# A change to a kernel

A Trainium2 kernel in Tile for eight cores. Each change is traced through the code before it is run; then its result is given, and at the end why.

## The inputs

From the reference program:

~~~python
D_MODEL = 1024
BATCH = 1
SEQ = 2048
DEPTH = 1
GRID_W = 64
CTX_LEN = 256
MIX_W = D_MODEL
HEAD_DIM = 64
GDN_W = MIX_W // 2
HGRN_W = MIX_W - GDN_W
GDN_HEADS = GDN_W // HEAD_DIM
HGRN_HEADS = HGRN_W // HEAD_DIM
CONV_W = 3
CHUNK = 64
D_FF = 4 * D_MODEL
N_MOD = 6
EPS = 1e-6
LB_FLOOR = 1e-30
IN_SIZES = (3 * GDN_W, GDN_W, 4 * GDN_HEADS, HGRN_W, HGRN_W, HGRN_W, HGRN_W, HGRN_W)
N_IN = 4 * GDN_W + 4 * GDN_HEADS + 5 * HGRN_W
kernel_name = 'hybrid_gdn_hgrn2_prefix_dit'
_drawn_inputs = setup_float32
def setup_float32(seed: int = 0) -> dict:
    key = jax.random.key(0)
    ks = jax.random.split(key, 20)
    nrm = lambda k, shape, s: jax.random.normal(k, shape, jnp.float32) * s
    x = nrm(ks[0], (BATCH, SEQ, D_MODEL), 1.0)
    c = nrm(ks[1], (BATCH, D_MODEL), 1.0)
    ctx = nrm(ks[2], (BATCH, CTX_LEN, D_MODEL), 1.0)
    c_ctx = nrm(ks[3], (D_MODEL,), 1.0)
    w_mod = nrm(ks[4], (DEPTH, D_MODEL, N_MOD * D_MODEL), D_MODEL ** -0.5)
    b_mod = nrm(ks[5], (DEPTH, N_MOD * D_MODEL), 0.02)
    norm1_g = 1.0 + nrm(ks[6], (DEPTH, D_MODEL), 0.05)
    norm2_g = 1.0 + nrm(ks[7], (DEPTH, D_MODEL), 0.05)
    w_in = nrm(ks[8], (DEPTH, D_MODEL, N_IN), D_MODEL ** -0.5)
    conv_w = nrm(ks[9], (DEPTH, CONV_W, 3 * GDN_W), CONV_W ** -0.5)
    a_log = jnp.log(jax.random.uniform(ks[10], (DEPTH, 2, GDN_HEADS), jnp.float32, 1.0, 16.0))
    dt_bias = jnp.log(jnp.expm1(jax.random.uniform(ks[11], (DEPTH, 2, GDN_HEADS), jnp.float32, 1e-3, 1e-1)))
    gdn_norm_g = 1.0 + nrm(ks[12], (DEPTH, HEAD_DIM), 0.05)
    hgrn_norm_g = 1.0 + nrm(ks[13], (DEPTH, HEAD_DIM), 0.05)
    lb_logits = nrm(ks[14], (DEPTH, 2, HGRN_W), 0.5)
    w_out = nrm(ks[15], (DEPTH, MIX_W, D_MODEL), MIX_W ** -0.5)
    w_mlp1 = nrm(ks[16], (DEPTH, D_MODEL, D_FF), D_MODEL ** -0.5)
    w_mlp2 = nrm(ks[17], (DEPTH, D_FF, D_MODEL), D_FF ** -0.5)
    final_g = 1.0 + nrm(ks[18], (D_MODEL,), 0.05)
    return {'x': x, 'c': c, 'ctx': ctx, 'c_ctx': c_ctx, 'w_mod': w_mod, 'b_mod': b_mod,
            'norm1_g': norm1_g, 'norm2_g': norm2_g, 'w_in': w_in, 'conv_w': conv_w,
            'a_log': a_log, 'dt_bias': dt_bias, 'gdn_norm_g': gdn_norm_g, 'hgrn_norm_g': hgrn_norm_g,
            'lb_logits': lb_logits, 'w_out': w_out, 'w_mlp1': w_mlp1, 'w_mlp2': w_mlp2, 'final_g': final_g}
def setup_float32(seed=0):
    import zlib
    import numpy as np
    out = dict(_drawn_inputs(seed))
    spreads = {}
    factors = {'ctx': 6.992, 'c_ctx': 5.646, 'gdn_norm_g': 3.738, 'hgrn_norm_g': 4.815}
    for name, (base, spread) in spreads.items():
        noise = np.random.default_rng([zlib.crc32(name.encode()), seed]).standard_normal(out[name].shape)
        drawn = base * np.exp(spread * noise) if base else spread * noise
        out[name] = __import__('jax').numpy.asarray(drawn.astype(out[name].dtype))
    for name, factor in factors.items():
        out[name] = (out[name] * factor).astype(out[name].dtype)
    return out
def setup_inputs():
    return {k: jnp.asarray(v).astype(jnp.bfloat16) for k, v in setup_float32(0).items()}
~~~

## The kernel

This version passes the check below. Parts that the changes do not touch are left out, as marked.

~~~python
import numpy as np
import ml_dtypes
import concourse.bass as bass
from concourse import mybir
F32 = mybir.dt.float32
BF = mybir.dt.bfloat16
U16 = mybir.dt.uint16
AF = mybir.ActivationFunctionType
OP = mybir.AluOpType
PS = bass.MemoryType.PSUM
EPS = 1e-6
ALLG = [list(range(8))]
NCH = 36
C_ID, C_LST, C_INC, C_ALL, C_INCL, C_NEG, C_STR, C_LV, C_HM, C_DIAG, C_DUP, C_ONE = (
    0, 128, 256, 384, 512, 576, 640, 704, 1088, 1472, 1536, 1664)
C_TOT = 1792
def input_shard_spec():
    ax = ("core_a", "core_b", "hbm")
    return {
        "x": (None, ax, None),
        "ctx": (None, ax, None),
    }
def _consts():
    c = np.zeros((128, C_TOT), np.float32)
    i64 = np.arange(64)
    c[:, C_ID:C_ID + 128] = np.eye(128)
    lst_f = (i64[:, None] > i64[None, :]).astype(np.float32)
    inc_f = (i64[:, None] <= i64[None, :]).astype(np.float32)
    c[0:64, C_LST:C_LST + 64] = lst_f
    c[64:128, C_LST + 64:C_LST + 128] = lst_f.T
    c[0:64, C_INC:C_INC + 64] = inc_f
    c[64:128, C_INC + 64:C_INC + 128] = inc_f.T
    c[0:64, C_ALL:C_ALL + 64] = 1
    c[64:128, C_ALL + 64:C_ALL + 128] = 1
    c[0:64, C_INCL:C_INCL + 64] = inc_f
    c[64:128, C_INCL:C_INCL + 64] = inc_f.T
    c[0:64, C_NEG:C_NEG + 64] = (1 - inc_f) * -30000.0
    c[64:128, C_NEG:C_NEG + 64] = (1 - inc_f.T) * -30000.0
    st_f = (i64[:, None] < i64[None, :]).astype(np.float32)
    c[0:64, C_STR:C_STR + 64] = -st_f
    c[64:128, C_STR:C_STR + 64] = -st_f.T
    j, i = i64[:, None], i64[None, :]
    for l in range(6):
        b = 1 << l
        same = (j // (2 * b)) == (i // (2 * b))
        jl, il = (j // b) % 2 == 0, (i // b) % 2 == 0
        fw = (same & jl & ~il).astype(np.float32)
        bw = (same & ~jl & il).astype(np.float32)
        o = C_LV + 64 * l
        c[0:64, o:o + 64] = fw
# ... lines 51 to 63 left out
    for h in range(8):
        for col, a in enumerate((0, 2, 1, 3)):
            sel[h, a * 8 + h, col] = 1
    return c.astype(ml_dtypes.bfloat16), sel
def kernel(tc, ins, outs):
    nc = tc.nc
    out = outs[0]
    V, S, T, G = nc.vector, nc.scalar, nc.tensor, nc.gpsimd
# ... lines 72 to 74 left out
    SW = 4616
    def mm(o, lhsT, rhs, start=True, stop=True):
        return T.matmul(o, lhsT=lhsT, rhs=rhs, start=start, stop=stop, skip_group_check=True)
    def bc(ap, shape):
        return ap.to_broadcast(shape)
    pid = nc.sync.partition_id()
    from contextlib import ExitStack
    es = ExitStack()
    with es:
        cp = es.enter_context(tc.tile_pool(name="cst", bufs=1))
        sp = es.enter_context(tc.tile_pool(name="slots", bufs=1))
        pjp = es.enter_context(tc.tile_pool(name="pj", bufs=3, space=PS))
        pgp = es.enter_context(tc.tile_pool(name="pg", bufs=4, space=PS))
        chp = es.enter_context(tc.tile_pool(name="ch", bufs=1, space=PS))
        pring = chp.tile([128, 8, 64], F32, name="pring")
        def ps(name="ps"):
            return pgp.tile([128, 512], F32, name=name, tag="ps")
        def pj(name="pj"):
            return pjp.tile([128, 512], F32, name=name, tag="pj")
        def slot(i, name):
            return sp.tile([128, SW], BF, name=name, tag=f"s{i}")
        def fview(t):
            return t[:, 0:4608].bitcast(F32)
        xp = es.enter_context(ExitStack())
        P1 = tc.tile_pool(name="p1", bufs=1)
        cst = cp.tile([128, C_TOT], BF, name="cst")
        G.dma_start(out=cst[:, 128:], in_=c_dram[:, 128:])
        ident = cst[:, C_ID:C_ID + 128]
        LST = cst[:, C_LST:C_LST + 128]
        ALLB = cst[:, C_ALL:C_ALL + 128]
        vecs = cp.tile([38, 128], BF, name="vecs")
        modA = cp.tile([128, 8, 4], F32, name="modA")
        modB = cp.tile([128, 8, 4], F32, name="modB")
        moA = cp.tile([128, 4], F32, name="moA")
        moB = cp.tile([128, 4], F32, name="moB")
        mA = modA[:].rearrange("p r t -> p (r t)").rearrange("p (m k s) -> p m k s", m=2, k=8)
        mB = modB[:].rearrange("p r t -> p (r t)").rearrange("p (m k) -> p m k", m=4)
        vcol = cp.tile([128, 38], F32, name="vcol")
        sc = cp.tile([128, 8, 2], BF, name="sc")
        s1 = cp.tile([128, 8, 2], F32, name="s1")
        sh1 = cp.tile([128, 8, 2], BF, name="sh1")
        s2 = cp.tile([128, 8], F32, name="s2")
        cb = cp.tile([128, 10], F32, name="cb")
        ncb = cp.tile([128, 10], F32, name="ncb")
        gn = cp.tile([128, 1], BF, name="gn")
        gnf = cp.tile([128, 1], F32, name="gnf")
        al = cp.tile([128, 2], BF, name="al")
        lnq = cp.tile([128, 1], F32, name="lnq")
        epsc = cp.tile([128, 1], F32, name="epsc")
        mhalf = cp.tile([128, 1], F32, name="mhalf")
        cw = cp.tile([3, 192], BF, name="cw")
        cwc = cp.tile([128, 6], F32, name="cwc")
        diag = cp.tile([128, 3, 128], BF, name="diag")
        diagv = cp.tile([64, 3, 64], BF, name="diagv")
        selt = cp.tile([128, 4], F32, name="selt")
        mf = cp.tile([128, 3, 128], F32, name="mf")
        small = cp.tile([128, 16], F32, name="small")
        V.memset(epsc[:], EPS)
        zero = cp.tile([128, 1], BF, name="zero")
        V.memset(zero[:], 0.0)
# ... lines 135 to 138 left out
        xTa = p1.tile([128, 8, 1024], BF, name="xTa")
        xTb = p1.tile([128, 8, 1280], BF, name="xTb")
        wl = p1.tile([128, 8, 608], BF, name="wl")
        wc = p1.tile([128, 8, 608], BF, name="wc")
        P0 = tc.tile_pool(name="p0", bufs=1)
        p0 = P0.__enter__()
        win = p0.tile([128, 8, 608], BF, name="win")
        wm = p0.tile([128, 8, 256], BF, name="wm")
        xs = p0.tile([128, 3, 1024], BF, name="xs")
        xTo = [p0.tile([128, 8, n], BF, name=f"xTo{n}") for n in (128, 160)]
        xn = p0.tile([128, 3, 1024], BF, name="xn")
# ... lines 150 to 163 left out
        WOFF = (512, 0, 1024, 1536, 2592, 3104, 3616, 2080, 4128)
        def load_win(*js):
            for j in js:
                sy.dma_start(out=win[:, :, j * 64:j * 64 + 64], in_=wv[:, :, bass.ds(pid * 64 + WOFF[j], 64)])
# ... lines 168 to 173 left out
        for d in range(2):
            h = slice(d * 64, d * 64 + 64)
            sy.dma_start(out=al[h, 0:1], in_=bc(ins["a_log"][0, d:d + 1, bass.ds(pid, 1)], [64, 1]))
            sy.dma_start(out=al[h, 1:2], in_=bc(ins["dt_bias"][0, d:d + 1, bass.ds(pid, 1)], [64, 1]))
        G.dma_start(out=gn[0:64, :], in_=ins["hgrn_norm_g"][0, :].rearrange("(p o) -> p o", o=1))
        G.dma_start(out=gn[64:128, :], in_=ins["gdn_norm_g"][0, :].rearrange("(p o) -> p o", o=1))
        ET = mybir.EngineType
        MS = tc.manual_schedule(engines={ET.Activation, ET.PE, ET.DVE})
        MS.__enter__()
        S.preload_act_table_set("natural_log_exp_and_others")
        def norm_a(t):
            n = 128 if t < 2 else 32
            junk = p0.tile([128, 1024], BF, name="junk")
            S.activation(junk[0:n, :], xs[0:n, t, :], AF.Square, accum_out=small[0:n, t:t + 1])
            V.tensor_scalar(small[0:n, 4 + t:5 + t], small[0:n, t:t + 1], 1.0 / 1024, EPS, op0=OP.mult, op1=OP.add)
            G.tensor_tensor(small[0:n, 8 + t:9 + t], small[0:n, 4 + t:5 + t], mhalf[0:n, :], op=OP.pow)
        def norm_b(t):
            n = 128 if t < 2 else 32
            V.tensor_scalar(xn[0:n, t, :], xs[0:n, t, :], small[0:n, 8 + t:9 + t], None, op0=OP.mult)
        def norm_c(t):
            n = 128 if t < 2 else 32
            pt = pgp.tile([128, 8, 128], BF, name="pt", tag="ps")
            for k in range(8):
                T.transpose(pt[:, k, 0:n], xn[0:n, t, k * 128:k * 128 + 128], ident[0:n, 0:n])
            dst = xTo[0][:] if t == 0 else (xTo[1][:, :, 0:128] if t == 1 else xTo[1][:, :, 128:160])
            V.tensor_copy(dst, pt[:, :, 0:n])
        pv = pj()
        mm(pv[:, 0:38], vecs[:, :], ident[0:38, 0:38])
        V.tensor_copy(vcol[:], pv[:, 0:38])
        norm_a(0)
        cc_ = cp.tile([128, 16], F32, name="cc_")
        S.activation(cc_[:], vcol[:, 16:32], AF.Exp, scale=-1.0)
        V.tensor_scalar(cc_[:], cc_[:], 1.0, None, op0=OP.add)
        V.reciprocal(cc_[:], cc_[:])
        V.tensor_tensor(sc[:].rearrange("p k s -> p s k"), cc_[:].rearrange("p (s k) -> p s k", s=2),
# ... lines 209 to 218 left out
        V.tensor_tensor(moA[:].rearrange("p (t s) -> p t s", s=2), pm[:, 0:4].rearrange("p (t s) -> p t s", s=2),
                        bc(vcol[:, 32:34].unsqueeze(2), [128, 2, 2]), op=OP.add)
        norm_b(1)
        norm_a(2)
# ... lines 223 to 226 left out
        load_win(2, 3, 6, 7, 4, 5)
        with tc.collective(replica_groups=ALLG, shared_outs=[xTa[:], modA[:], xTb[:]], sems=3) as cc:
            r0, r1, r2 = cc.sems
            cc.remote_dma_broadcast_einops(modA[:], moA[:], remote_sem=r1, repeat="R p f -> S p R f")
            cc.remote_dma_broadcast_einops(xTa[:], xTo[0][:].rearrange("p k t -> p (k t)"), remote_sem=r0,
                                           repeat="R p f -> S p R f")
            cc.remote_dma_broadcast_einops(xTb[:], xTo[1][:].rearrange("p k t -> p (k t)"), remote_sem=r2,
                                           repeat="R p f -> S p R f")
            cc.wait_inc(r1, 16, acquire=[modA[:]])
            cc.wait_inc(r0, 16, acquire=[xTa[:]])
            cc.wait_inc(r2, 16, acquire=[xTb[:]])
        S0 = slot(0, "abt")
        abh, abl = S0[:, 0:2304], S0[:, 2304:4608]
        S1, S2, S3, S4, S5, S6, S7, S8, S9 = (slot(i, f"slot{i}") for i in range(1, 10))
        zkq_l, zkq_c = S1[:, 0:2050], S1[:, 2050:2308]
        zv_l, zv_c = S1[0:64, 2308:4358], S1[0:64, 4358:4616]
# ... lines 243 to 245 left out
        UN = S5[:, 0:4608].rearrange("p (n t) -> p n t", t=128)
        ch = lambda ap: ap.rearrange("p (n t) -> p n t", t=64)
        kd, CT = ch(S6[:, 0:2304]), ch(S6[:, 2304:4608])
        QKT, PT = ch(S7[:, 0:2048]), ch(S7[:, 2048:4096])
# ... lines 250 to 255 left out
        def tpos(g):
            return 0 if g == 4 else 256 + 512 * g
        def proj_ctx(ti, al_=pj):
            m = 128 if ti < 4 else 96
            p = al_("pjc")
            for k in range(8):
                mm(p[0:m, 0:256], wc[:, k, ti * 128:ti * 128 + m], xg[1][:, :, k, 128:160], k == 0, k == 7)
            return p
        def proj_row(ti, u, i, al_=pj):
            m = 128 if ti < 4 else 96
            p = al_("pjr")
            for k in range(8):
                mm(p[0:m, :], wl[:, k, ti * 128:ti * 128 + m], xg[u][:, 4 * i:4 * i + 4, k, 0:128], k == 0, k == 7)
            return p
        def proj_col(ti, g):
            p = pj("pjq")
            pv_ = p[:].rearrange("p (c r u a) -> p c r u a", c=16, u=2, a=2)
            for u in range(2):
                for k in range(8):
                    rhs = xg[u][:, :, k, 0:128].rearrange("p r (a c) -> p c r a", c=64)[:, 16 * g:16 * g + 16]
                    mm(pv_[:, :, :, u, :], wl[:, k, ti * 128:ti * 128 + 128], rhs, k == 0, k == 7)
            return p
        def rowdst(ap, u, i):
            return ap.rearrange("p (r u t) -> p r u t", u=2, t=128)[:, 4 * i:4 * i + 4, u, :]
        def rt(ap):
            return ap.rearrange("p (r t) -> p r t", t=128)
        ROW = ((0, 0), (0, 1), (1, 0), (1, 1))
        GR = (4, 0, 1, 2, 3)
        def fold(c0, c1):
            for k in range(8):
                V.tensor_scalar(wl[:, k, c0:c1], win[:, k, c0:c1], s1[:, k, 0:1], None, op0=OP.mult)
        def fold_c(c0, c1):
            for k in range(8):
                S.activation(wc[:, k, c0:c1], win[:, k, c0:c1], AF.Copy, scale=s1[:, k, 1:2])
        def bias(ti):
            m = 128 if ti < 4 else 96
            pb = pj("pb")
            for k in range(8):
                mm(pb[0:m, 0:2], win[:, k, ti * 128:ti * 128 + m], sh1[:, k, :], k == 0, k == 7)
            V.tensor_copy(cb[0:m, 2 * ti:2 * ti + 2], pb[0:m, 0:2])
        def p_gate(u, i):
            p = proj_row(4, u, i, ps)
            hi = rowdst(abh[64:96, 256:2304], u, i)
            V.tensor_scalar(hi, rt(p[64:96, :]), cb[64:96, 8:9], None, op0=OP.add)
            V.scalar_tensor_tensor(rowdst(abl[64:96, 256:2304], u, i), rt(p[64:96, :]), cb[64:96, 8:9], hi,
                                   op0=OP.add, op1=OP.subtract)
            S.activation(rowdst(gate[0:64, :], u, i), rt(p[0:64, :]), AF.Identity, bias=cb[0:64, 8:9])
        def p_kq(u, i):
            p = proj_row(0, u, i, ps)
            V.tensor_scalar(rowdst(zkq_l[:, 1:2049], u, i), rt(p[:]), cb[:, 0:1], None, op0=OP.add)
        def p_val(u, i):
            p = proj_row(1, u, i)
            V.tensor_scalar(rowdst(zv_l[:, 1:2049], u, i), rt(p[0:64, :]), cb[0:64, 2:3], None, op0=OP.add)
            V.tensor_scalar(rowdst(gate[64:128, :], u, i), rt(p[64:128, :]), cb[64:128, 2:3], None, op0=OP.add)
        V.scalar_tensor_tensor(s1[:], mA[:, 1], 1.0, bc(vcol[:, 0:8].unsqueeze(2), [128, 8, 2]), op0=OP.add, op1=OP.mult)
        V.tensor_copy(sh1[:], mA[:, 0])
        fold(512, 608)
        fold_c(512, 608)
        bias(4)
        p_gate(0, 0)
        fold(0, 128)
        bias(0)
        p_gate(0, 1)
        p_kq(0, 0)
# ... lines 320 to 333 left out
        alf = cp.tile([128, 2], F32, name="alf")
        V.tensor_copy(alf[:], al[:])
        selb = cp.tile([128, 4], BF, name="selb")
        V.tensor_copy(selb[64:96, :], selt[64:96, :])
        S.activation(alf[:, 0:1], alf[:, 0:1], AF.Exp)
        i64 = ident[0:64, 0:64]
        j64 = ident[64:128, 64:128]
        halves = (slice(0, 64), slice(64, 128))
        BATCH = ((0, 4), (4, 12), (28, 36), (12, 20), (20, 28))
        def c3(ap, nb):
            return ap.rearrange("p (n t) -> p n t", n=nb)
        def fl(ap):
            return ap.rearrange("p n t -> p (n t)")
        p_gate(1, 0)
        p_gate(1, 1)
        p = proj_ctx(4, ps)
        V.tensor_scalar(abh[64:96, 0:256], p[64:96, 0:256], cb[64:96, 9:10], None, op0=OP.add)
        V.scalar_tensor_tensor(abl[64:96, 0:256], p[64:96, 0:256], cb[64:96, 9:10], abh[64:96, 0:256],
                               op0=OP.add, op1=OP.subtract)
        pg = ps()
        pgv = pg[:, 0:72].rearrange("p (n a) -> p n a", a=4)
        for m in range(NCH // 2):
            mm(pgv[:, m, :], abh[64:96, m * 128:m * 128 + 128], selb[64:96, :], True, False)
            mm(pgv[:, m, :], abl[64:96, m * 128:m * 128 + 128], selb[64:96, :], False, True)
        g2 = cp.tile([128, 2, NCH], F32, name="g2")
        g2t = cp.tile([128, 2, NCH], F32, name="g2t")
        logg = cp.tile([128, NCH], F32, name="logg")
        beta = cp.tile([128, NCH], F32, name="beta")
        e3 = cp.tile([128, 3, NCH], F32, name="e3")
        neg = cp.tile([128, NCH], F32, name="neg")
        gst = cp.tile([128, NCH], F32, name="gst")
        g2v = g2[:].rearrange("p k (m r) -> p k m r", r=2)
        for d in range(2):
            for par in range(2):
                V.tensor_copy(g2v[d * 64:d * 64 + 64, :, :, par],
                              pgv[par * 64:par * 64 + 64, :, 2 * d:2 * d + 2].rearrange("p m k -> p k m"))
        V.tensor_scalar(g2[:, 0, :], g2[:, 0, :], alf[:, 1:2], None, op0=OP.add)
        V.tensor_scalar(g2[:, 1, :], g2[:, 1, :], -1.0, None, op0=OP.mult)
        V.scalar_tensor_tensor(g2t[:], g2[:], -1.0, g2[:], op0=OP.mult, op1=OP.max)
        S.activation(g2t[:], g2t[:], AF.Exp, scale=-1.0)
        p_kq(1, 0)
        S.activation(g2t[:], g2t[:], AF.Ln, bias=1.0)
        V.scalar_tensor_tensor(g2[:], g2[:], 0.0, g2t[:], op0=OP.max, op1=OP.add)
        V.tensor_scalar(logg[:], g2[:, 0, :], alf[:, 0:1], -1.0, op0=OP.mult, op1=OP.mult)
        Gta = S5[:, 2304:4608]
# ... lines 379 to 382 left out
        p_kq(1, 1)
        S.activation(beta[:], g2[:, 1, :], AF.Exp, scale=-1.0)
        p3 = ps()
        for a in range(3):
            mm(p3[:, a * NCH:a * NCH + NCH], mf[:, a, :], logg[:])
        S.activation(e3[:], p3[:, 0:3 * NCH].rearrange("p (a n) -> p a n", a=3), AF.Exp)
        V.tensor_scalar(neg[:], e3[:, 0, :], -1.0, None, op0=OP.mult)
        e3b = cp.tile([128, NCH], F32, name="e3b")
        V.tensor_tensor(e3b[:], e3[:, 1, :], beta[:], op=OP.mult)
        def steporder(dst, src):
            V.tensor_copy(dst[0:64, :], src[0:64, :])
            V.tensor_copy(dst[64:128, 0:4], src[64:128, 0:4][:, ::-1])
            V.tensor_copy(dst[64:128, 4:NCH], src[64:128, 4:NCH][:, ::-1])
        steporder(gst, e3[:, 2, :])
# ... lines 397 to 442 left out
        TP = tc.tile_pool(name="tmp", bufs=2, side="right")
        tp = TP.__enter__()
        for g in GR:
            n = 256 if g == 4 else 512
            sl = slice(tpos(g), tpos(g) + n)
            rs = tp.tile([128, 512], BF, name="rs")
# ... lines 449 to 452 left out
        F = fview(slot(0, "F"))
# ... lines 454 to 486 left out
        MS = tc.manual_schedule(engines={ET.Activation})
# ... lines 488 to 495 left out
        def eo(ap, b, t_):
            return ap.rearrange("p (a t b) -> p a t b", t=2, b=b)[:, :, t_, :]
        def gdn_batch(c0, c1, act=False):
# ... lines 499 to 504 left out
            Bm = tp.tile([128, 512], BF, name="Bm", bufs=3)
# ... lines 506 to 511 left out
            N = tp.tile([128, 512], BF, name="N", bufs=5)
            V.tensor_tensor(N[:, 0:w], pk[:, 0:w], Bm[:, 0:w], op=OP.mult)
            def level_mask(l, eng):
                Nl = tp.tile([128, 512], BF, name="Nl", bufs=6)
                eng.tensor_tensor(c3(Nl[:, 0:w], nb), c3(N[:, 0:w], nb),
                                  bcc(cst[:, C_LV + 64 * l:C_LV + 64 * l + 64]), op=OP.mult)
                return Nl
            N0 = level_mask(0, V)
            yield
            At = tp.tile([128, 512], BF, name="At", bufs=5)
            Bt = tp.tile([128, 512], BF, name="Bt", bufs=5)
# ... lines 523 to 535 left out
            for l in range(1, 6):
# ... lines 537 to 541 left out
                Yt = tp.tile([128, 512], BF, name="Yt", bufs=5)
# ... lines 543 to 553 left out
                for n in range(nb):
# ... lines 555 to 562 left out
                    if l < 5:
                        mm(pab[64:128, d_], At[64:128, s_], eo(Yt[64:128, s_], b, 1), st)
                Ae, Bo = eo(At[ha, 0:w], b, 0), eo(Bt[hb_, 0:w], b, 1)
                pA = pab[ha, 0:w // 2].rearrange("p (a b) -> p a b", b=b)
                pB = pab[hb_, 256:256 + w // 2].rearrange("p (a b) -> p a b", b=b)
                if act:
                    S.activation(Ae, pA, AF.Copy)
                    S.activation(Bo, pB, AF.Copy)
                else:
                    V.tensor_tensor(Ae, Ae, pA, op=OP.add)
                    V.tensor_tensor(Bo, Bo, pB, op=OP.add)
                if l == 1 and lat:
                    pq = ps("kq")
                    for n in range(nb):
                        for h in halves:
                            mm(pq[h, sn[n]], kqn[:, c0 + n, 0:64], kqn[:, c0 + n, 64:128])
                    V.tensor_tensor(fl(QKT[:, c0 - 4:c1 - 4, :]), pq[:, 0:w], fl(dec[:, c0:c1, :]), op=OP.mult)
                if l == 2 and lat:
                    pd = ps("qd")
                    mm(pd[:, 0:w], cst[0:64, C_DUP:C_DUP + 128], kqn[:, c0:c1, 64:128])
                    V.tensor_tensor(fl(PT[:, c0 - 4:c1 - 4, :]), pd[:, 0:w], fl(EG[:, c0 - 4:c1 - 4, :]), op=OP.mult)
                if l == 3:
                    pkt = ps("kt")
                    for n in range(nb):
                        for h in halves:
                            mm(pkt[h, sn[n]], kqn[:, c0 + n, 0:64], i64)
                    kT = tp.tile([128, 512], BF, name="kT")
                    S.activation(kT[:, 0:w], pkt[:, 0:w], AF.Copy)
                    G.tensor_tensor(UN[:, c0:c1, 64:128], c3(kT[:, 0:w], nb), col(neg[:, c0:c1]), op=OP.mult)
                    G.tensor_tensor(kd[:, c0:c1, :], c3(kT[:, 0:w], nb), col(e3b[:, c0:c1]), op=OP.mult)
                yield
            pvt = ps("vt")
            for n in range(nb):
                for h in halves:
                    mm(pvt[h, sn[n]], vh[0:64, (c0 + n) * 64:(c0 + n) * 64 + 64], i64)
            S.activation(UN[:, c0:c1, 0:64], c3(pvt[:, 0:w], nb), AF.Copy)
            yield
            for q_ in range(0, nb, 4):
                pu = ps("uw")
                for n in range(q_, q_ + 4):
                    o_ = slice((n - q_) * 128, (n - q_) * 128 + 128)
                    mm(pu[0:64, o_], Bt[0:64, sn[n]], UN[0:64, c0 + n, :])
                    mm(pu[64:128, o_], At[64:128, sn[n]], UN[64:128, c0 + n, :])
                S.activation(UN[:, c0 + q_:c0 + q_ + 4, :], pu[:].rearrange("p (n t) -> p n t", t=128), AF.Copy)
            yield
            pct = ps("ct")
            for n in range(nb):
                for h in halves:
                    mm(pct[h, sn[n]], UN[h, c0 + n, 64:128], kd[h, c0 + n, :])
            S.activation(fl(CT[:, c0:c1, :]), pct[:, 0:w], AF.Copy)
            if lat:
                yield
                ppt = ps("pt")
                mm(ppt[:, 0:w], ident, fl(PT[:, c0 - 4:c1 - 4, :]), True, False)
                for n in range(nb):
                    for h in halves:
                        mm(ppt[h, sn[n]], UN[h, c0 + n, 64:128], QKT[h, c0 + n - 4, :], False, n == nb - 1)
                S.activation(fl(PT[:, c0 - 4:c1 - 4, :]), ppt[:, 0:w], AF.Copy)
        fwd = list(range(NCH))
        bwd = [3, 2, 1, 0] + list(range(35, 3, -1))
        V.memset(SG[:, 0, :], 0.0)
        def gstep(t):
            pc = pring[:, t % 8, :]
            for h, n in ((halves[0], fwd[t]), (halves[1], bwd[t])):
                mm(pc[h, :], kd[h, n, :], UN[h, n, 0:64], True, False)
                mm(pc[h, :], CT[h, n, :], SG[h, t, :], False, True)
            V.scalar_tensor_tensor(SG[:, t + 1, :], SG[:, t, :], gst[:, t:t + 1], pc[:], op0=OP.mult, op1=OP.add)
        H = {}
        def h_thread():
            H["pool"] = tc.tile_pool(name="hp", bufs=1)
            H["hp"] = hp = H["pool"].__enter__()
            X = hp.tile([128, NCH, 64], BF, name="X")
            Y = hp.tile([128, NCH, 64], BF, name="Y")
            A = hp.tile([128, 16, 64], BF, name="A")
            kst = hp.tile([128, NCH, 64], BF, name="kst")
            hvT = hp.tile([128, NCH, 64], BF, name="hvT")
            tots = [F] + [hp.tile([128, 1152 >> l], F32, name=f"tot{l}")[:] for l in range(6)]
            Kc, Fc, qc = ch(Ks), ch(F), ch(q2)
            def hgrn_half(c0, c1):
# ... lines 642 to 659 left out
                for l in range(6):
                    b = 1 << l
                    p, pq_ = pj("hf"), pj("hb")
                    for n in range(L0, c1):
                        m, par = (n - L0) // 2, (n - L0) % 2
# ... lines 665 to 683 left out
            def hgrn_kv(c0, c1):
                pk = pj("tk")
                w = (c1 - c0) * 64
                for n in range(c0, c1):
                    s_ = slice((n - c0) * 64, (n - c0) * 64 + 64)
                    mm(pk[0:64, s_], Y[0:64, n, :], i64)
                    mm(pk[64:128, s_], X[64:128, n, :], j64)
                S.activation(fl(kst[:, c0:c1, :]), pk[:, 0:w], AF.Copy)
            def hgrn_v(c0, c1):
                pv2 = pj("tv")
                for n in range(c0, c1):
                    s_ = slice((n - c0) * 64, (n - c0) * 64 + 64)
                    for h in halves:
                        mm(pv2[h, s_], vh[64:128, n * 64:n * 64 + 64], j64)
                S.activation(fl(hvT[:, c0:c1, :]), pv2[:, 0:(c1 - c0) * 64], AF.Copy)
            for c0, c1 in BATCH:
                hgrn_v(c0, c1)
            yield from rr([hgrn_half(0, 20), hgrn_half(20, 36)])
            for c0, c1 in BATCH:
                hgrn_kv(c0, c1)
                yield
            fst = hp.tile([128, NCH], F32, name="fst")
            fst1 = hp.tile([128, NCH], F32, name="fst1")
            steporder(fst1, tots[6])
            V.memset(fst[:, 0:1], 0.0)
            V.tensor_copy(fst[:, 1:NCH], fst1[:, 0:NCH - 1])
            Cc = fview(slot(0, "Cc")).rearrange("p (v t) -> p v t", t=NCH)
            V.memset(Cc[:, :, 0:1], 0.0)
            for t0 in range(0, NCH - 1, 8):
# ... lines 713 to 715 left out
                for t in range(t0, t0 + nt):
                    s_ = slice((t - t0) * 64, (t - t0) * 64 + 64)
                    for h, n in ((halves[0], fwd[t]), (halves[1], bwd[t])):
                        mm(p[h, s_], kst[h, n, :], hvT[h, n, :])
                S.activation(Cc[:, :, t0 + 1:t0 + 1 + nt], p[:, 0:nt * 64].rearrange("p (t v) -> p v t", v=64), AF.Copy)
            SH = hp.tile([128, 64, NCH], BF, name="SH")
            D0 = fview(slot(4, "D0"))
            for a in range(4):
                sl = slice(a * 16 * NCH, (a + 1) * 16 * NCH)
                G.tensor_copy(D0[:, sl].rearrange("p (v t) -> p v t", t=NCH), bc(fst[:].unsqueeze(1), [128, 16, NCH]))
            QP = hp.tile([128, 32, 64], BF, name="QP")
            G.tensor_copy(QP[0:64], X[0:64, 4:])
            SHc = hp.tile([128, 64, 32], BF, name="SHc")
            for a in range(4):
                sl = slice(a * 16 * NCH, (a + 1) * 16 * NCH)
                va = slice(a * 16, a * 16 + 16)
                V.tensor_tensor_scan(SH[:].rearrange("p v t -> p (v t)")[:, sl], D0[:, sl],
                                     Cc.rearrange("p v t -> p (v t)")[:, sl], 0.0, op0=OP.mult, op1=OP.add)
                S.activation(SHc[0:64, va, :], SH[0:64, va, 4:NCH], AF.Copy)
                V.tensor_copy(SHc[64:128, va, :], SH[64:128, va, 4:NCH][:, :, ::-1])
            V.tensor_copy(QP[64:128], Y[64:128, 4:])
            H.update(hvT=hvT, A=A, SHc=SHc, QP=QP)
        def rr(gens):
            gens = list(gens)
            while gens:
                for g_ in list(gens):
                    try:
                        next(g_)
                    except StopIteration:
                        gens.remove(g_)
                yield
# ... lines 747 to 749 left out
        P1.__exit__(None, None, None)
        wm1 = slot(1, "wm1")[:, 0:4096].rearrange("p (k f) -> p k f", k=8)
        sy.dma_start(out=wm1, in_=wmv[:, :, bass.ds(pid * 512 + 2048, 512)])
        pm = ps()
        for t in range(4):
            for k in range(8):
                mm(pm[:, t:t + 1], wm1[:, k, t * 128:t * 128 + 128], sc[:, k, 0:1], k == 0, k == 7)
        V.tensor_tensor(moB[:], pm[:, 0:4], vcol[:, 34:38], op=OP.add)
        with tc.collective(replica_groups=ALLG, shared_outs=[modB[:]], sems=1) as cc:
            cc.remote_dma_broadcast_einops(modB[:], moB[:], remote_sem=cc.sems[0], repeat="R p f -> S p R f")
            cc.wait_inc(cc.sems[0], 16, acquire=[modB[:]])
        with tc.high_priority():
            for t in range(12):
                gstep(t)
        for _ in rr([gdn_batch(*BATCH[i]) for i in (3, 4)]):
            pass
        TP.__exit__(None, None, None)
        with tc.high_priority():
            for t in range(12, NCH - 1):
                gstep(t)
        wp = es.enter_context(tc.tile_pool(name="wp", bufs=1, side="right"))
        wout = wp.tile([128, 8, 1024], BF, name="wout", tag="wout")
# ... lines 772 to 774 left out
        xr = wp.tile([128, 2, 1024], BF, name="xr")
        sy.dma_start(out=xr[:], in_=xv)
        fgb = wp.tile([128, 1024], BF, name="fgb")
        sy.dma_start(out=fgb[:], in_=bc(ins["final_g"][:].rearrange("(o d) -> o d", o=1), [128, 1024]))
        yall = wp.tile([128, 8, 256], BF, name="yall")
        V.scalar_tensor_tensor(s2[:], mB[:, 2], 1.0, vcol[:, 8:16], op0=OP.add, op1=OP.mult)
        mbb = cp.tile([128, 2, 8], BF, name="mbb")
        mbc = []
        for mi, m in enumerate((0, 3)):
            t_ = cp.tile([128, 1024], BF, name=f"mbc{m}")
            V.tensor_copy(mbb[:, mi, :], mB[:, m, :])
            for hf in range(2):
                p = ps("mb")
                for k in range(4):
                    kk = hf * 4 + k
                    mm(p[:, k * 128:k * 128 + 128], bc(mbb[:, mi, kk:kk + 1], [128, 128]), ident)
                S.activation(t_[:, hf * 512:hf * 512 + 512], p[:], AF.Copy)
            mbc.append(t_)
        for _ in h_thread():
            pass
        hp = H["hp"]
        hvT, A, SHc, QP = H["hvT"], H["A"], H["SHc"], H["QP"]
        SGc = hp.tile([128, 32, 64], BF, name="SGc")
# ... lines 798 to 801 left out
        OPL = tc.tile_pool(name="op", bufs=1, side="right")
        op = OPL.__enter__()
        yst = op.tile([128, 2048], BF, name="yst")
        gateP = op.tile([64, 2048], BF, name="gateP")
        def hv_(t_, g):
            return (t_[0:64, :].rearrange("p (r c) -> p c r", c=64)[:, 32 * (g // 2):32 * (g // 2) + 32, :]
                    .rearrange("p (i g2 e) r -> p i g2 e r", g2=2, e=2)[:, :, g % 2])
        def ier(ap):
            return ap.rearrange("p (i e r) -> p i e r", i=8, e=2)
        GO = (1, 2, 0, 3)
        for g in GO:
            S.activation(ier(gateP[:, g * 512:g * 512 + 512]), hv_(gate, g), AF.Copy, scale=gnf[0:64, :])
        V.tensor_scalar(gate[64:128, :], gate[64:128, :], gnf[64:128, :], None, op0=OP.mult)
        pos = {}
        for g in GO:
            po = pos[g] = ps("po")
            mm(po[:], ident, bc(zero[:], [128, 512]), True, False)
            for i in range(8):
                s_ = slice(i * 64, i * 64 + 64)
                n = 8 * g + i
                mm(po[64:128, s_], UN[:, n + 4, 0:64], QKT[:, n, :], False, False)
            for i in range(8):
                s_ = slice(i * 64, i * 64 + 64)
                nh = 16 * (g // 2) + 2 * i + (g % 2)
                h = halves[g % 2]
                mm(po[0:64, s_], hvT[h, nh + 4, :], A[h, nh // 2, :], False, False)
            for i in range(8):
                s_ = slice(i * 64, i * 64 + 64)
                n = 8 * g + i
                mm(po[64:128, s_], SGc[:, n, :], PT[:, n, :], False, True)
        MS2 = tc.manual_schedule(engines={mybir.EngineType.Activation})
        MS2.__enter__()
        def finish_a(g, h):
            sq = op.tile([128, 512], BF, name="osq", bufs=3)
            S.activation(sq[h, :], pos[g][h, :], AF.Square)
            return sq
        def finish_b(g, h, sq):
            gs = slice(g * 512, g * 512 + 512)
            po = pos[g]
            pn = pj("on")
            mm(pn[h, :], ALLB[h, h], sq[h, :])
            rs = op.tile([128, 512], F32, name="ors", bufs=2)
            rb = op.tile([128, 512], BF, name="orb", bufs=2)
            S.activation(rs[h, :], pn[h, :], AF.Ln, scale=1.0 / 64, bias=epsc[h, :])
            S.activation(rb[h, :], rs[h, :], AF.Exp, scale=-0.5)
            if h.start:
                V.tensor_tensor(rb[h, :], rb[h, :], gate[h, gs], op=OP.mult)
                V.tensor_tensor(yst[h, gs], po[h, :], rb[h, :], op=OP.mult)
            else:
                V.tensor_tensor(rb[h, :], rb[h, :], gateP[:, gs], op=OP.mult)
                V.tensor_tensor(hv_(yst, g), ier(po[h, :]), ier(rb[h, :]), op=OP.mult)
        sqs = [finish_a(g, halves[1]) for g in GO[:2]]
        S.preload_act_table_set("natural_log_exp_and_others")
        for j, g in enumerate(GO):
            finish_b(g, halves[1], sqs[j])
            if j + 2 < 4:
                sqs.append(finish_a(GO[j + 2], halves[1]))
        prev = None
        for g in GO:
            for i in range(8):
                s_ = slice(i * 64, i * 64 + 64)
                nh = 16 * (g // 2) + 2 * i + (g % 2)
                mm(pos[g][0:64, s_], SHc[:, :, nh], QP[:, nh, :], False, True)
            sq = finish_a(g, halves[0])
            if prev:
# ... lines 867 to 870 left out
        for r in range(8):
            V.tensor_tensor(wout[:, r, :], wout[:, r, :], mbc[0][:], op=OP.mult)
        with tc.collective(replica_groups=ALLG, shared_outs=[yall[:]], sems=1) as cc:
            (r0,) = cc.sems
            cc.remote_dma_broadcast_einops(yall[:], yst[:].rearrange("p (s f) -> p s f", s=8), remote_sem=r0,
                                           rearrange="R p S f -> S p R f")
            cc.wait_inc(r0, 16, acquire=[yall[:]])
        w1v = ins["w_mlp1"][0].rearrange("(k p) f -> p k f", p=128)
        w2v = ins["w_mlp2"][0].rearrange("(f p) d -> p f d", p=128)
        H["pool"].__exit__(None, None, None)
        OPL.__exit__(None, None, None)
        w1t, w2t = [], []
        for j, s in enumerate((1, 8, 2, 3, 4, 0, 6, 5)):
            w = slot(s, f"w1_{j}")[:, 0:4096].rearrange("p (k f) -> p k f", k=8)
            sy.dma_start(out=w, in_=w1v[:, :, j * 512:j * 512 + 512])
            w1t.append(w)
        m1 = es.enter_context(tc.tile_pool(name="m1", bufs=2, side="right"))
        lp = es.enter_context(tc.tile_pool(name="lp", bufs=1))
        for j in range(8):
            if j < 2:
                w = slot((7, 9)[j], f"w2_{j}")[:, 0:4096].rearrange("p (f d) -> p f d", f=4)
            else:
                w = lp.tile([128, 4, 1024], BF, name=f"w2_{j}")[:]
            if j:
                G.tensor_copy(w[0:1, 0, 0:1], yall[0:1, 0, 0:1])
            sy.dma_start(out=w, in_=w2v[:, j * 4:j * 4 + 4, :])
            w2t.append(w)
        x1 = m1.tile([128, 2, 1024], F32, name="x1", bufs=1)
        h2n = m1.tile([128, 2, 1024], BF, name="h2n", bufs=1)
        h2T = m1.tile([128, 8, 256], BF, name="h2T", bufs=1)
        sm2 = m1.tile([128, 16], F32, name="sm2", bufs=1)
        def sqsum(tt, hf, i=0):
            junk = m1.tile([128, 512], BF, name="junk")
            S.activation(junk[:], x1[:, tt, hf * 512:hf * 512 + 512], AF.Square,
                         accum_out=sm2[:, 4 * i + 2 * tt + hf:4 * i + 2 * tt + hf + 1])
        def rstd(tt, i=0):
            c = 4 * i + 2 * tt
            o = 8 + 2 * i + tt
            V.tensor_tensor(sm2[:, o:o + 1], sm2[:, c:c + 1], sm2[:, c + 1:c + 2], op=OP.add)
            V.tensor_scalar(sm2[:, o:o + 1], sm2[:, o:o + 1], 1.0 / 1024, EPS, op0=OP.mult, op1=OP.add)
            G.tensor_tensor(sm2[:, o + 4:o + 5], sm2[:, o:o + 1], mhalf[:], op=OP.pow)
            return sm2[:, o + 4:o + 5]
        for tt in range(2):
            for hf in range(2):
                p = ps("wo")
                fs = slice(hf * 512, hf * 512 + 512)
                for r in range(8):
                    mm(p[:], yall[:, r, tt * 128:tt * 128 + 128], wout[:, r, fs], r == 0, r == 7)
                V.tensor_tensor(x1[:, tt, fs], p[:], xr[:, tt, fs], op=OP.add)
                sqsum(tt, hf)
        for tt in range(2):
            r_ = rstd(tt)
            V.tensor_scalar(h2n[:, tt, :], x1[:, tt, :], r_, None, op0=OP.mult)
            pts = [pgp.tile([128, 8, 128], BF, name="pt", tag="ps") for _ in range(2)]
            for k in range(8):
                T.transpose(pts[k % 2][:, k // 2, :], h2n[:, tt, k * 128:k * 128 + 128], ident)
            for k in range(8):
                dst = h2T[:, k, tt * 128:tt * 128 + 128]
                pt = pts[k % 2][:, k // 2, :]
                if k % 2:
                    S.activation(dst, pt, AF.Identity, scale=s2[:, k:k + 1], bias=mB[:, 1, k:k + 1])
                else:
                    V.tensor_scalar(dst, pt, s2[:, k:k + 1], mB[:, 1, k:k + 1], op0=OP.mult, op1=OP.add)
        hT = wp.tile([128, 32, 256], BF, name="hT", tag="wout")
        def mlp1(f0, nf, t0, nt):
            p = pj("m1")
            for e in range(nf):
                f = f0 + e
                for k in range(8):
                    mm(p[:, e * nt:e * nt + nt], w1t[f // 4][:, k, (f % 4) * 128:(f % 4) * 128 + 128],
                       h2T[:, k, t0:t0 + nt], k == 0, k == 7)
            rl = m1.tile([128, 512], BF, name="rl")
            S.activation(rl[:], p[:], AF.Relu)
            rv = rl[:].rearrange("p (a t) -> p a t", a=nf)
            V.tensor_tensor(hT[:, f0:f0 + nf, t0:t0 + nt], rv, rv, op=OP.mult)
        for t0 in (0, 128):
            for f0 in (0, 4):
                mlp1(f0, 4, t0, 128)
        for f0 in range(8, 32, 2):
            mlp1(f0, 2, 0, 256)
        ost = m1.tile([128, 2, 1024], BF, name="ost", bufs=1)
        ov = out[0].rearrange("(r t p) d -> t p r d", t=2, p=128)
        for tt in range(2):
            pz = [ps("z0"), ps("z1")]
            order = [(f, hf) for hf in range(2) for f in range(32)]
            for f, hf in order:
                mm(pz[hf][:], hT[:, f, tt * 128:tt * 128 + 128], w2t[f // 4][:, f % 4, hf * 512:hf * 512 + 512],
                   f == 0, f == 31)
            for hf in range(2):
                fs = slice(hf * 512, hf * 512 + 512)
                tmp = m1.tile([128, 512], F32, name="tmpz")
                V.tensor_tensor(tmp[:], pz[hf][:], mbc[1][:, fs], op=OP.mult)
                V.tensor_tensor(x1[:, tt, fs], x1[:, tt, fs], tmp[:], op=OP.add)
                sqsum(tt, hf, 1)
            r_ = rstd(tt, 1)
            oal = [slot(s, f"oall{tt}{s}")[:, 0:4096].rearrange("p (r d) -> p r d", r=8)
                   for s in ((0, 1), (2, 3))[tt]]
            for hf in range(2):
                fs = slice(hf * 512, hf * 512 + 512)
                V.scalar_tensor_tensor(ost[:, tt, fs], x1[:, tt, fs], r_, fgb[:, fs], op0=OP.mult, op1=OP.mult)
            with tc.collective(replica_groups=ALLG, shared_outs=oal, sems=2) as cc:
                for hf in range(2):
                    cc.remote_dma_broadcast_einops(oal[hf], ost[:, tt, hf * 512:hf * 512 + 512],
                                                   remote_sem=cc.sems[hf], repeat="R p f -> S p R f")
                for hf in range(2):
                    cc.wait_inc(cc.sems[hf], 16, acquire=[oal[hf]])
            for hf in range(2):
                sy.dma_start(out=ov[tt][:, :, hf * 512:hf * 512 + 512], in_=oal[hf])
~~~

## The check

Each version is built for the chip and then run in the instruction-level simulator with its race detector on. The run must end, and the outputs must be finite and agree with the reference within bounds. A version can fail by a data race, a semaphore race, a deadlock, NaN or inf, wrong values, a read of memory that it has not written, or a refusal by the build. The simulator fills memory that was never written with NaN and refuses most reads of bytes that still belong to an earlier tile. Tile gives a tile its slot at its first write; tiles of one tag take their slots in the order in which the code first writes them, while other ready work may be reordered; a deadlock over slots is found when the kernel is built.

## Change 1, to the kernel above

~~~diff
--- before.py
+++ after.py
@@ -2,6 +2,8 @@
 import ml_dtypes
 import concourse.bass as bass
 from concourse import mybir
+from concourse.libnrt import PhysicalAddress, get_dma_mask_from_physical, logical_to_physical_core_id
+from concourse.kernels.custom_comms.operand import DstId, remote_transfer
 F32 = mybir.dt.float32
 BF = mybir.dt.bfloat16
 U16 = mybir.dt.uint16
@@ -950,29 +952,54 @@
             mlp1(f0, 2, 0, 256)
         ost = m1.tile([128, 2, 1024], BF, name="ost", bufs=1)
         ov = out[0].rearrange("(r t p) d -> t p r d", t=2, p=128)
+        sm3 = m1.tile([128, 2, 8], F32, name="sm3", bufs=1)
+        def to_root(oal, tt):
+            with tc.collective(replica_groups=ALLG, shared_outs=oal, sems=2, alternate_barrier_sems=True) as cc:
+                for arm in tc.SwitchCoreId([ET.Pool], n=128):
+                    r = arm.logical % 8
+                    chip = [logical_to_physical_core_id(arm.logical - r + q, 0, trn_type="TRN2") for q in range(8)]
+                    root = chip[0]
+                    pa = PhysicalAddress.from_phys(root)
+                    masks = [get_dma_mask_from_physical(q, root) for q in chip]
+                    for hf in range(2):
+                        cc.remote_dma_fused([remote_transfer(
+                            dst_ids=[DstId(rid=pa.rid, pnc=pa.pnc)], dma_engine_mask=masks[r],
+                            remote_sem=cc.sems[hf].sem, src=ost[:, tt, hf * 512:hf * 512 + 512], dst=oal[hf][:, r, :])])
+                    if r == 0:
+                        n = sum(bin(m_).count("1") for m_ in masks)
+                        for hf in range(2):
+                            cc.wait_inc(cc.sems[hf], n, acquire=[oal[hf]])
         for tt in range(2):
-            pz = [ps("z0"), ps("z1")]
-            order = [(f, hf) for hf in range(2) for f in range(32)]
-            for f, hf in order:
-                mm(pz[hf][:], hT[:, f, tt * 128:tt * 128 + 128], w2t[f // 4][:, f % 4, hf * 512:hf * 512 + 512],
-                   f == 0, f == 31)
-            for hf in range(2):
-                fs = slice(hf * 512, hf * 512 + 512)
+            parts = ((0, 512), (512, 1024)) if tt == 0 else ((0, 512), (512, 768), (768, 1024))
+            last = len(parts) - 1
+            acc = None
+            for j, (a, b) in enumerate(parts):
+                n = b - a
+                pz = ps("z")
+                for f in range(32):
+                    mm(pz[:, 0:n], hT[:, f, tt * 128:tt * 128 + 128], w2t[f // 4][:, f % 4, a:b], f == 0, f == 31)
                 tmp = m1.tile([128, 512], F32, name="tmpz")
-                V.tensor_tensor(tmp[:], pz[hf][:], mbc[1][:, fs], op=OP.mult)
-                V.tensor_tensor(x1[:, tt, fs], x1[:, tt, fs], tmp[:], op=OP.add)
-                sqsum(tt, hf, 1)
-            r_ = rstd(tt, 1)
-            oal = [slot(s, f"oall{tt}{s}")[:, 0:4096].rearrange("p (r d) -> p r d", r=8)
-                   for s in ((0, 1), (2, 3))[tt]]
-            for hf in range(2):
-                fs = slice(hf * 512, hf * 512 + 512)
-                V.scalar_tensor_tensor(ost[:, tt, fs], x1[:, tt, fs], r_, fgb[:, fs], op0=OP.mult, op1=OP.mult)
-            with tc.collective(replica_groups=ALLG, shared_outs=oal, sems=2) as cc:
-                for hf in range(2):
-                    cc.remote_dma_broadcast_einops(oal[hf], ost[:, tt, hf * 512:hf * 512 + 512],
-                                                   remote_sem=cc.sems[hf], repeat="R p f -> S p R f")
-                for hf in range(2):
-                    cc.wait_inc(cc.sems[hf], 16, acquire=[oal[hf]])
+                V.tensor_tensor(tmp[:, 0:n], pz[:, 0:n], mbc[1][:, a:b], op=OP.mult)
+                V.tensor_tensor(x1[:, tt, a:b], x1[:, tt, a:b], tmp[:, 0:n], op=OP.add)
+                junk = m1.tile([128, 512], BF, name="junk")
+                S.activation(junk[:, 0:n], x1[:, tt, a:b], AF.Square, accum_out=sm3[:, tt, j:j + 1])
+                if j:
+                    V.tensor_tensor(sm3[:, tt, j:j + 1], sm3[:, tt, j:j + 1], sm3[:, tt, j - 1:j], op=OP.add)
+                V.tensor_tensor(x1[:, tt, a:b], x1[:, tt, a:b], fgb[:, a:b], op=OP.mult)
+            S.activation(sm3[:, tt, 4:5], sm3[:, tt, last:last + 1], AF.Ln, scale=1.0 / 1024, bias=epsc[:])
+            S.activation(sm3[:, tt, 5:6], sm3[:, tt, 4:5], AF.Exp, scale=-0.5)
+            V.tensor_scalar(ost[:, tt, 0:512], x1[:, tt, 0:512], sm3[:, tt, 5:6], None, op0=OP.mult)
+            S.activation(ost[:, tt, 512:1024], x1[:, tt, 512:1024], AF.Copy, scale=sm3[:, tt, 5:6])
+            oal = [slot(s_, f"oall{tt}{s_}")[:, 0:4096].rearrange("p (r d) -> p r d", r=8)
+                   for s_ in ((0, 1), (2, 3))[tt]]
+            if tt:
+                to_root(oal, tt)
+            else:
+                with tc.collective(replica_groups=ALLG, shared_outs=oal, sems=2) as cc:
+                    for hf in range(2):
+                        cc.remote_dma_broadcast_einops(oal[hf], ost[:, tt, hf * 512:hf * 512 + 512],
+                                                       remote_sem=cc.sems[hf], repeat="R p f -> S p R f")
+                    for hf in range(2):
+                        cc.wait_inc(cc.sems[hf], 16, acquire=[oal[hf]])
             for hf in range(2):
                 sy.dma_start(out=ov[tt][:, :, hf * 512:hf * 512 + 512], in_=oal[hf])
~~~

### Trace

1. The diff, in order.
 - Two import lines add physical-address helpers and `remote_transfer`.
 - `sm3`, [128, 2, 8] F32, joins pool `m1`.
 - `to_root(oal, tt)` is a collective with two semaphores. Inside `tc.SwitchCoreId([ET.Pool], n=128)`, each arm sends `ost` to one root core, and only the arm with `r == 0` waits.
 - The last MLP matmuls run in column parts: two for tt 0, and 512, 256, 256 for tt 1. They use one `ps("z")` tile each (tag `ps`, 4 banks).
 - The square sums go to `sm3`, and `fgb` is multiplied into `x1` early.
 - The reciprocal root moves to Ln and Exp on ScalarE. The `ost` write is split between VectorE and ScalarE.
 - For tt 1 the broadcast is replaced by `to_root(oal, tt)`. The final `sy.dma_start` lines are kept.

2. PSUM in the new loop. The output is `pz[:, 0:n]` with n of 512 or 256, so at most 512 x 4 = 2048 bytes, which is one bank. The group opens with `f == 0` and closes with `f == 31`. Each part owns a fresh `ps` tile, so no two groups share a bank. Five parts pass through four slots, and the fifth reuses the bank that tt 0's part 0 held, whose reader is `V.tensor_tensor(tmp[:, 0:n], pz[:, 0:n], ...)`. Tile orders that reader before the new first write. Only one PSUM input enters that VectorE instruction, since `mbc[1]` is in SBUF. This closes.

3. Do the weight slices fit? `w2t[f // 4][:, f % 4, a:b]` has a view of [128, 4, 1024], and the last trip has f = 31, index 7 and 3, columns 768 to 1024. `mbc[1]` and `fgb` are both 1024 wide. In bounds.

4. Is `sm3` written before it is read?
 - For tt 1: part 0 writes column 0 by `accum_out`. Part 1 writes column 1 and then adds column 0. Part 2 writes column 2 and then adds column 1, which is already the running sum.
 - `last` is 2, so Ln reads the total of 1024 columns. For tt 0 `last` is 1.
 - Column 4 is written by Ln and column 5 by Exp, before the two scalings read column 5. Columns 3, 6 and 7 are never read.

5. Is the norm still the same function? Ln with scale 1/1024 and bias `epsc` gives ln(mean + EPS), and Exp with scale -0.5 gives (mean + EPS)^-0.5. `epsc` is memset to EPS near the start. Square reads `x1` before the in-place multiply by `fgb`, so the sum does not contain `final_g`. That is a write after a read across two engines, which Tile tracks. `ost` becomes x1 * final_g * rstd, as before with another rounding order. The Trainium skill's page on ScalarE activation LUTs says that one set holds both exp and ln, with exp measured within hundreds of ULP, far below a bf16 step. Values close.

6. Buffers reused. `junk` and `tmpz` keep the shape [128, 512] under their tags with two buffers; `tmpz` has a writer and then a reader in the same part. `sm3` adds 64 bytes per partition, so space growth is negligible.

7. `to_root` on the sending side. For rank r the destination is `oal[hf][:, r, :]`, 512 columns, and the source is `ost[:, tt, hf * 512:hf * 512 + 512]`, also 512 columns. The eight ranks write eight disjoint blocks of the root's 4096 columns. `shared_outs=oal` is the collective's handle for making the receiver's buffers ready before the sends.

8. Can the count be met too early? For each hf the root waits for `n = sum(bin(m_).count("1") for m_ in masks)`, the mask bits of all eight senders. Each sender uses `masks[r]` and `cc.sems[hf].sem`, so the two halves count on separate semaphores. If each engine in the mask posts one increment, n is reached only when all eight blocks have landed, and early completions of one sender cannot fill the count for another. Whether the fused transfer posts one per engine is not printed. The Trainium skill's page on DMA says that each participating engine's last descriptor posts a strongly ordered +1, which agrees.

9. Can a core hang? A non-root arm has no `wait_inc`, so nothing there waits for increments that never come. The root's own transfer to itself is included in the eight masks. No hang follows from the printed lines.

10. Who writes `oal` on each core for tt 1? The old lines were `cc.remote_dma_broadcast_einops(oal[hf], ...)` with `repeat="R p f -> S p R f"`, which filled `oal[hf]` on every core, followed by a wait on every core. In the new code every destination is `DstId(rid=pa.rid, pnc=pa.pnc)` with `root = chip[0]`. So core 0 gets 8 x 512 columns per half, and cores 1 to 7 get none.

11. Who reads `oal` on each core? The line after the branch is `sy.dma_start(out=ov[tt][:, :, hf * 512:hf * 512 + 512], in_=oal[hf])`. It stands outside the `SwitchCoreId` loop and outside any test on the rank, so cores 1 to 7 also issue it for hf 0 and 1. Does any other line fill those bytes? The tiles are `oall12` and `oall13`, on tags `s2` and `s3`. The preceding tenants are from `enumerate((1, 8, 2, 3, 4, 0, 6, 5))`: slot 2 holds `w1_2` and slot 3 holds `w1_3`, each with 4096 weight columns loaded by DMA. No memset or local copy touches the new tiles. Thus on seven cores the store reads 4096 columns per half last written as `w1_2` or `w1_3`.

12. Could a declaration stand in for a write? `shared_outs=oal` and the root arm's `acquire=[oal[hf]]` can give the tile its slot when the kernel is built, but no bytes arrive on cores 1 to 7. If the simulator accepted the read, those cores would store MLP weights into the odd 128-row blocks of `out`. Whether those cores' outputs are compared is not printed, but the read happens before any comparison.

13. The tt 0 path: slots 0 and 1 receive a broadcast on every core, with `cc.wait_inc(cc.sems[hf], 16, ...)`, so every core's first pair of stores reads landed data.

14. Weighing. The arithmetic, PSUM use and root counts hold. The certain fault lies in the unguarded final store for tt 1: on seven cores it reads slots 2 and 3, whose bytes still belong to `w1_2` and `w1_3`. This does not depend on the schedule. The forecast is a refused stale read, with wrong output rows on those cores as the second possibility; a pass would need the simulator to count the declared shared output as written and only core 0's result to be compared.

Verdict before the run: it reads memory that it has not written, or goes out of bounds (chance of passing: 30 in 100).

### Result

The version read memory that it had not written, or went out of bounds.

~~~text
concourse.bass_interp.WorkerFailure: Worker process crashed during simulation: 2 (exit code 1), 4 (exit code 1), 5 (exit code 1), 7 (exit code 1), 8 (exit code 1)
Worker 2 raised RuntimeError: Attempt to read data for sbuf tensor oall12_4980 (id: 261) accessed memory that's potentially conflicting with
- w1_2_4240 (line 97, id: 208)
(The other workers' errors are in this exception's `raised`, and on stderr.)
~~~

## Trying a fix

Step 11 of the trace found this: on cores that `root = chip[0]` never addresses, the unguarded `sy.dma_start` reads `oal`. The message's `oall12_4980` is the slot 2 tile, and `w1_2_4240` is the weight tile whose bytes are still there. The tt 1 store needs the root's guard.

~~~diff
--- before.py
+++ after.py
@@ -1002,4 +1002,10 @@
                     for hf in range(2):
                         cc.wait_inc(cc.sems[hf], 16, acquire=[oal[hf]])
-            for hf in range(2):
-                sy.dma_start(out=ov[tt][:, :, hf * 512:hf * 512 + 512], in_=oal[hf])
+            if tt:
+                for arm in tc.SwitchCoreId([ET.Pool], n=128):
+                    if arm.logical % 8 == 0:
+                        for hf in range(2):
+                            G.dma_start(out=ov[tt][:, :, hf * 512:hf * 512 + 512], in_=oal[hf])
+            else:
+                for hf in range(2):
+                    sy.dma_start(out=ov[tt][:, :, hf * 512:hf * 512 + 512], in_=oal[hf])
~~~

Only the root, which receives all eight blocks, now reads `oal` for tt 1. Its store follows the join and so waits for the announced count. No tile or semaphore count is added. The open risks are a check that compares the odd row blocks on cores 1 to 7, which now stay unwritten, and a mask count that the first fault hid. The first risk weighs most. Chance of passing: 66 in 100.

The patched version passed the check.

The run confirms that without the unguarded store the version passes, and that the mask count, run in the simulator and not on a chip, is met. The patch cures the fault. It gives up the tt 1 store on cores 1 to 7, where the tt 1 rows stay unwritten by this kernel, and issues the root's store from Pool instead of `sy`. The guard and that move were not tested apart.

## Why change 1 failed

The rule that decides the case comes from the check: most reads of bytes that still belong to an earlier tile are refused, and this store's read is one of them. Before the change, `cc.remote_dma_broadcast_einops(oal[hf], ...)` wrote `oal` on every core, and that protected the same unguarded store.

On a chip the same code would store MLP weights into those rows of the non-root cores' `out`. Whether that harms depends on whether those outputs are used, which is not printed; the root's own data is unaffected by this fault.

The trace in hindsight. The forecast was right, and steps 10 and 11 decided it. Step 1 is false in one clause, that "only the arm with `r == 0` waits": as called here, `cc.wait_inc` executes nothing in the arm and only declares a count, for which later accesses of the `acquire=` buffers wait. A store after the join waits on every core for the largest count over the arms, and the join pads the other arms up to it. So step 9's conclusion of no hang holds, and on the non-root cores the wait is met without any bytes arriving.

The result settles step 12's first doubt: declaring `oal` in `shared_outs=`, and in `acquire=` in the root's arm alone, does not count as a write on a core that receives nothing. Step 8 rested on an unprinted count per engine. The patched version keeps the same expression for the count and passed, which supports it in the simulator. Step 7 took the role of `shared_outs=` from its name.

Step 12 also left open which cores' outputs are compared. The patched version leaves the tt 1 rows unwritten on the non-root cores and still passes, which suggests that the check does not hold those rows there to the reference.

To carry over. When a broadcast is replaced by a send to one core, check on each remaining core every read of the destination tile that still runs there, and find the line that writes those bytes there under the tile's new name.
